# A change to a kernel

A Trainium2 kernel in Tile. Each change is traced through the code before it is run; then its result is given, and at the end why.

## The inputs

From the reference program:

~~~python
D_MODEL = 1024
BATCH = 1
SEQ = 512
DEPTH = 2
DEC_BATCH = 8
DEC_SEQ = 1
PAST_LEN = 4096
PAGE_SIZE = 128
N_META = 16
N_EVEN = (DEPTH + 1) // 2
N_ODD = DEPTH // 2
A_HEADS = 4
A_DK = 128
A_DV = 128
A_W = A_HEADS * A_DK
B_HEADS = 8
B_N = 64
B_W = B_HEADS * B_N
B_DECAY_LORA = 64
B_AAA_LORA = 64
B_GATE_LORA = 128
B_PROJ = 3 * B_W + B_DECAY_LORA + B_AAA_LORA + B_GATE_LORA
EVEN_PROJ = 4 * A_W + B_PROJ
EVEN_MIX = A_W + B_W
RWKV_GN_EPS = 64e-5
C_HEADS = 4
C_DK = 128
C_DV = 256
C_KW = C_HEADS * C_DK
C_VW = C_HEADS * C_DV
C_GATE_LORA = 16
C_GATE_TAU = 16.0
ODD_PROJ = 2 * C_KW + 2 * C_VW + C_GATE_LORA
D_FF = 2816
CHUNK = 32
RMS_EPS = 1e-6
kernel_name = 'hgrn2_rwkv7_gla_macaron_step'
~~~

The reference program's inputs, by name, type and shape:

~~~text
x_prompt: float32 [1, 512, 1024]
x_sample: float32 [8, 1, 1024]
state_hgrn: float32 [1, 8, 4, 128, 128]
state_rwkv: float32 [1, 8, 8, 64, 64]
state_rwkv_shift: float32 [1, 8, 1792]
state_gla: float32 [1, 8, 4, 128, 256]
meta_tokens: float32 [16, 1024]
norm_ffn1: float32 [2, 1024]
ffn1_gate: float32 [2, 1024, 2816]
ffn1_up: float32 [2, 1024, 2816]
ffn1_down: float32 [2, 2816, 1024]
norm_mix: float32 [2, 1024]
even_w_in: float32 [1, 1024, 3840]
hgrn_lb: float32 [1, 512]
hgrn_norm: float32 [1, 512]
rwkv_mu: float32 [1, 1792]
rwkv_w0: float32 [1, 512]
rwkv_w2: float32 [1, 64, 512]
rwkv_a0: float32 [1, 512]
rwkv_a2: float32 [1, 64, 512]
rwkv_g2: float32 [1, 128, 512]
rwkv_kk: float32 [1, 512]
rwkv_ka: float32 [1, 512]
rwkv_rk: float32 [1, 512]
rwkv_ln_w: float32 [1, 512]
rwkv_ln_b: float32 [1, 512]
even_w_out: float32 [1, 1024, 1024]
odd_w_in: float32 [1, 1024, 3088]
gla_gate_up: float32 [1, 16, 512]
gla_gate_b: float32 [1, 512]
gla_norm: float32 [1, 256]
odd_w_out: float32 [1, 1024, 1024]
norm_ffn2: float32 [2, 1024]
ffn2_gate: float32 [2, 1024, 2816]
ffn2_up: float32 [2, 1024, 2816]
ffn2_down: float32 [2, 2816, 1024]
final_norm: float32 [1024]
~~~

## The kernel

This version passes the check below. Parts that the changes do not touch are left out, as marked.

~~~python
import math
from contextlib import ExitStack, contextmanager
from itertools import chain
import numpy as np
import concourse.bass as bass
import concourse.tile as tile
from concourse import mybir
from concourse._compat import with_exitstack
F32 = mybir.dt.float32
F32R = mybir.dt.float32r
U8 = mybir.dt.uint8
AF = mybir.ActivationFunctionType
ALU = mybir.AluOpType
AX = mybir.AxisListType
T = 536
TP = 528
PARTS = [(0, 272), (272, 536)]
NM = 16
NB = 8
D = 1024
NK = 8
DFF = 2816
FT = 22
EPS = 1e-6
GN_EPS = 64e-5
DECAY_C = math.exp(-0.5)
CHUNKS = [(0, 16)] + [(16 + 64 * j, 64) for j in range(8)]
LEVELS = [1, 2, 4, 8, 16, 32, 64]
VECS = [
    ("norm_ffn1", 16), ("norm_mix", 16), ("norm_ffn2", 16), ("final_norm", 8),
    ("hgrn_lb", 4), ("hgrn_norm", 4), ("rwkv_mu", 14), ("rwkv_w0", 4), ("rwkv_a0", 4),
    ("rwkv_kk", 4), ("rwkv_ka", 4), ("rwkv_rk", 4), ("rwkv_ln_w", 4), ("rwkv_ln_b", 4),
    ("gla_gate_b", 4), ("gla_norm", 2),
]
VROW = {}
_r = 0
for _n, _c in VECS:
    VROW[_n] = _r
    _r += _c
NVEC = _r
NT = 6
NBD = 4
HRATE = 0.6
WPRIO = 0
CF_ID, CF_ONE, CF_BONE, CF_MG, CF_II, CF_RM, CF_END = 0, 128, 256, 384, 896, 1152, 1688
CU_R, CU_G, CU_END = 0, 6 * 256, 6 * 256 + 8 * 128
def const_arrays():
    p = np.arange(128)
    h, t = p // 64, p % 64
    same = h[:, None] == h[None, :]
    row, col = t[:, None], t[None, :]
    eye = np.eye(128, dtype=np.float32)
    cf = np.zeros((128, CF_END), np.float32)
    cf[:, CF_ID:CF_ID + 128] = eye
    cf[:, CF_ONE:CF_ONE + 128] = 1.0
    cf[:, CF_BONE:CF_BONE + 128] = same
    up_strict = same & (row < col)
    up_incl = row <= np.arange(64)[None, :]
    cf[:, CF_MG:CF_MG + 512] = np.concatenate(
        [same & (col < row), up_strict, up_incl, up_strict, up_incl], axis=1)
    cf[:, CF_II:CF_II + 256] = np.concatenate([eye, eye], axis=1)
    rm = np.ones((T,), np.float32)
    for c0, _ in CHUNKS:
        rm[c0] = 0.0
    rm[TP:] = 0.0
    cf[:, CF_RM:CF_RM + T] = rm[None, :]
    cu = np.zeros((128, CU_END), np.float32)
    for i, b in enumerate(LEVELS[:6]):
        low = same & (row // (2 * b) == col // (2 * b)) & ((row // b) % 2 == 1) & ((col // b) % 2 == 0)
        cu[:, CU_R + 256 * i:CU_R + 256 * i + 256] = np.concatenate([low, low.T], axis=1)
    s, u = p[:, None], p[None, :]
    cu[:, CU_G:CU_G + 128] = s == u
    for i, b in enumerate(LEVELS):
        m = (s // (2 * b) == u // (2 * b)) & ((u // b) % 2 == 1) & ((s // b) % 2 == 0)
        cu[:, CU_G + 128 * (i + 1):CU_G + 128 * (i + 2)] = m
    return cf, cu
@with_exitstack
def trunk(ctx, tc, A, O):
    nc = tc.nc
    P = 128
    cnt = [0]
    def til(pool, shape, tag, dt=F32, bufs=None):
        cnt[0] += 1
        kw = {} if bufs is None else {"bufs": bufs}
        return pool.tile(shape, dt, tag=tag, name=f"{tag}_{cnt[0]}", **kw)
    cst = ctx.enter_context(tc.tile_pool(name="cst", bufs=1))
    act = ctx.enter_context(tc.tile_pool(name="act", bufs=1))
    wpool = ctx.enter_context(tc.tile_pool(name="wpool", bufs=3))
    dram = ctx.enter_context(tc.tile_pool(name="dram", bufs=2, space=bass.MemoryType.DRAM))
    rings = {}
    @contextmanager
    def psum(**sizes):
        with ExitStack() as es:
            for tag, n in sizes.items():
                rings[tag] = es.enter_context(tc.tile_pool(name=f"ps{tag}", bufs=n, space=bass.MemoryType.PSUM))
            yield
    def bank(tag="m"):
        return til(rings[tag], [P, 512], tag)
    cf = til(cst, [P, CF_END], "cf")
    cu = til(cst, [P, CU_END], "cu", U8)
    ident = cf[:, CF_ID:CF_ID + P]
    ones = cf[:, CF_ONE:CF_ONE + P]
    bones = cf[:, CF_BONE:CF_BONE + P]
# ... lines 104 to 110 left out
    def vec(name, i):
        r = VROW[name] + i
        return vcol[:, r:r + 1]
    def wide(lhsT, rhs, fn, parts=PARTS, tag="m"):
        for a, b in parts:
            ps = bank(tag)
            nc.tensor.matmul(ps[:, :b - a], lhsT, rhs[:, a:b], start=True, stop=True)
            fn(ps[:, :b - a], slice(a, b))
    X = {}
    npool = ctx.enter_context(tc.tile_pool(name="npool", bufs=1))
    def sum_to_rstd(acc, scale, lhs, out):
        wide(lhs, acc, lambda ps, sl: nc.scalar.activation(out[:, sl], ps, AF.Sqrt, bias=epst[:, 0:1], scale=scale))
        nc.vector.reciprocal(out, out)
    def squares(tiles):
        acc = None
        for ap in tiles:
            if acc is None:
                acc = til(npool, [P, T], "acc")
                nc.scalar.activation(acc, ap, AF.Square)
            else:
                sq = til(npool, [P, T], "sq")
                nc.scalar.activation(sq, ap, AF.Square)
                nc.vector.tensor_add(acc, acc, sq)
        return acc
    def norm_split(name, l, sl=slice(0, T)):
        for k in range(NK):
            g = vec(name, 8 * l + k)
            x = X['x'][:, k, sl]
            nc.scalar.activation(hh[:, k, sl], x, AF.Copy, scale=g)
            nc.vector.scalar_tensor_tensor(hl[:, k, sl], x, g, hh[:, k, sl].bitcast(F32), ALU.mult, ALU.subtract)
    def norm_rstd():
        acc = squares([X['x'][:, k] for k in range(NK)])
        rstd = til(npool, [P, T], "rstd", bufs=2)
        sum_to_rstd(acc, 1.0 / D, ones, rstd)
        return rstd
    def norm_in(name, l):
        norm_split(name, l)
        return norm_rstd()
    def unit(w, r0, c0, nk):
        raw = til(wpool, [P, NK, P], "raw", bufs=2)
        hi = til(wpool, [P, NK, P], "whi", F32R, bufs=2)
        lo = til(wpool, [P, NK, P], "wlo", F32R, bufs=2)
        nc.sync.dma_start(raw[:, :nk], w[r0:r0 + nk * P, c0:c0 + P].rearrange("(k p) m -> p k m", p=P))
        with tc.high_priority(WPRIO):
            nc.scalar.copy(hi[:, :nk], raw[:, :nk])
            nc.vector.tensor_sub(lo[:, :nk], raw[:, :nk], hi[:, :nk].bitcast(F32))
        return hi, lo
    def dense(u, nk, rh, rl, fn, parts=PARTS):
        hi, lo = u
        for a, b in parts:
            ps = bank("d")
            o = ps[:, :b - a]
            for k in range(nk):
                h, l = rh(k)[:, a:b], rl(k)[:, a:b]
                nc.tensor.matmul(o, hi[:, k], h, start=(k == 0), stop=False)
                nc.tensor.matmul(o, hi[:, k], l, start=False, stop=False)
                nc.tensor.matmul(o, lo[:, k], h, start=False, stop=(k == nk - 1))
            fn(o, slice(a, b))
    def proj(w, c0, fn, parts=PARTS, u=None):
        dense(u or unit(w, 0, c0, NK), NK, lambda k: hh[:, k], lambda k: hl[:, k], fn, parts)
    def scaled(out, rstd):
        return lambda ps, sl: nc.vector.tensor_mul(out[:, sl], ps, rstd[:, sl])
    def ffn(l, pre, rstd, first=None, done=None):
        wg, wu, wd = A[f"{pre}_gate"][l], A[f"{pre}_up"][l], A[f"{pre}_down"][l]
        with tc.tile_pool(name="ffn", bufs=2) as fp:
            for k0, k1 in ((0, 8), (8, 16), (16, 22)):
# ... lines 177 to 191 left out
                for m in range(NK):
                    def add(ps, sl, xv=X['x'][:, m]):
                        nc.vector.scalar_tensor_tensor(xv[:, sl], ps, 0.5, xv[:, sl], ALU.mult, ALU.add)
                    dense(unit(wd, 128 * k0, 128 * m, nk), nk, lambda k: hid[k][0], lambda k: hid[k][1], add)
                    if done is not None and k1 == FT:
                        done(m)
    def mix_out(w, part):
        for m in range(NK):
            xv = X['x'][:, m]
            proj(w, 128 * m, lambda ps, sl: nc.vector.tensor_add(xv[:, sl], ps, xv[:, sl]), [part])
            yield
    def gla_core(hp, q, k, f, vs, emit_o, s_out, hb):
        nv = len(vs)
        W = 128 * nv
        acc = til(hp, [P, 4, P], "acc", bufs=hb)
# ... lines 207 to 261 left out
        S = [None]
# ... lines 263 to 267 left out
        for c in range(4):
            pkc = bank()
            nc.tensor.matmul(pkc[:, :W], ktm[:, c], vt[:, c], start=True, stop=True)
            s2 = til(hp, [P, W], "S", bufs=5 * hb)
            nc.vector.scalar_tensor_tensor(s2, S[-1], dch[:, c:c + 1], pkc[:, :W], ALU.mult, ALU.add)
            S.append(s2)
        nc.sync.dma_start(s_out, S[-1])
        yield
        for i in range(nv):
            vsl = slice(128 * i, 128 * i + 128)
# ... lines 278 to 282 left out
            for c in range(4):
                nc.tensor.matmul(ov[:, c], vt[:, c, vsl], acc[:, c], start=True, stop=False)
                nc.tensor.matmul(ov[:, c], S[c + 1][:, vsl], q[:, NM + P * c:NM + P * c + P], start=False, stop=True)
            emit_o(i, oc, slice(NM, TP))
            yield
    def gla_step(hp, q, k, f, vs, emit_o, st_in, st_out, hb, nb):
        nv = len(vs)
        W = 128 * nv
        vtm = til(hp, [NB, W], "vsm", bufs=hb)
        pv = bank()
        for i in range(nv):
            nc.tensor.transpose(pv[0:NB, 128 * i:128 * i + 128], vs[i][:, TP:T], ident)
        nc.scalar.copy(vtm, pv[0:NB, :W])
        dv = til(dram, [NB, W], f"dv{nv}")
        nc.sync.dma_start(dv, vtm)
        dvf = dv.rearrange("b w -> (b w)")
        po = bank()
        for b0 in range(0, NB, nb):
            full = [P, nb, W]
            bs = slice(TP + b0, TP + b0 + nb)
            vb = til(hp, full, "vb", bufs=hb)
            nc.sync.dma_start(vb.rearrange("p b w -> p (b w)"), dvf[b0 * W:(b0 + nb) * W].partition_broadcast(P))
            st = til(hp, full, "st", bufs=hb)
            nc.sync.dma_start(st, st_in[b0:b0 + nb].rearrange("b k v -> k b v"))
            nc.gpsimd.tensor_mul(vb, vb, k[:, bs].unsqueeze(2).to_broadcast(full))
            nc.vector.tensor_mul(st, st, f[:, bs].unsqueeze(2).to_broadcast(full))
            nc.vector.tensor_add(st, st, vb)
            nc.sync.dma_start(st_out[b0:b0 + nb].rearrange("b k v -> k b v"), st)
            for b in range(nb):
                for i in range(nv):
                    c = NB * i + b0 + b
                    nc.tensor.matmul(po[:, c:c + 1], st[:, b, 128 * i:128 * i + 128],
                                     q[:, TP + b0 + b:TP + b0 + b + 1], start=True, stop=True)
            yield
        for i in range(nv):
            emit_o(i, po[:, NB * i:NB * i + NB], slice(TP, T))
    def even_mixer(rstd, xd, left):
        w_in = A["even_w_in"][0]
        c0 = 2048
        right = ExitStack()
        mx = right.enter_context(tc.tile_pool(name="mx", bufs=1, side="right"))
        g2 = til(mx, [P, 512], "g2")
        lg = til(mx, [P, T], "lg")
        shl = til(mx, [P, 14, 9], "shl")
        R = [dict(sl=til(mx, [P, 4, T], f"sl{p}"), r=til(mx, [P, T], f"r{p}"), wc=til(mx, [P, 9], f"wc{p}"))
             for p in range(4)]
        oa = [til(mx, [P, T], f"oa{h}") for h in range(4)]
        nc.scalar.dma_start(g2, A["rwkv_g2"][0])
        with psum(d=4, m=4):
            with tc.tile_pool(name="etmp", bufs=1, side="right") as tmp:
                rwkv_in(tmp, rstd, w_in, c0, g2, lg, shl, R)
        with psum(d=2, m=2, w=4):
            pb = right.enter_context(tc.tile_pool(name="pb", bufs=1, side="right"))
            he = ExitStack()
            hp = he.enter_context(tc.tile_pool(name="hp", bufs=1))
            th = hgrn_thread(hp, rstd, w_in, oa)
            tw = waves(pb, R)
            state = {"h": True}
            late = None
            credit = 0.0
            def late_steps():
                hgrn_norm(oa)
                yield
                for p in range(4):
                    yield from rpost(pb, p, R[p], g2, lg, 0)
            xp = None
            for w in tw:
                if state["h"]:
                    credit += HRATE
                    while credit >= 1.0 and state["h"]:
                        credit -= 1.0
                        if next(th, None) is None:
                            state["h"] = False
                            he.close()
                            xp = left.enter_context(tc.tile_pool(name="xp1", bufs=1))
                            enter(xp, xd)
                elif w >= 6:
                    if late is None:
                        late = late_steps()
                    next(late, None)
            if state["h"]:
                for _ in th:
                    pass
                he.close()
                xp = left.enter_context(tc.tile_pool(name="xp1", bufs=1))
                enter(xp, xd)
            if late is None:
                late = late_steps()
            for _ in late:
                pass
            for p in (0, 2):
                gens = [rpost(pb, i, R[i], g2, lg, 1) for i in (p, p + 1)]
                while gens:
                    gens = [g for g in gens if next(g, 0) is None]
            for part in PARTS:
                for _ in mix_out(A["even_w_out"][0], part):
                    pass
                norm_split("norm_ffn2", 0, slice(*part))
        right.close()
    def hgrn_norm(oa):
        acc = squares(oa)
        ro = til(npool, [P, T], "rstd", bufs=2)
        sum_to_rstd(acc, 1.0 / 512, ones, ro)
        for k in range(4):
            nc.vector.tensor_mul(oa[k], oa[k], ro)
            gcol = vec("hgrn_norm", k)
            nc.scalar.activation(hh[:, k], oa[k], AF.Copy, scale=gcol)
            nc.vector.scalar_tensor_tensor(hl[:, k], oa[k], gcol, hh[:, k].bitcast(F32), ALU.mult, ALU.subtract)
    def hgrn_thread(hp, rstd, w_in, oa):
        lb = til(hp, [P, 4], "lb")
        oml = til(hp, [P, 4], "oml")
        l4 = vcol[:, VROW["hgrn_lb"]:VROW["hgrn_lb"] + 4]
        pe = til(hp, [P, 4], "pe")
        nc.vector.tensor_sub(pe, l4, l4)
        nc.scalar.activation(pe, pe, AF.Exp)
        rs = til(hp, [P, 4], "rs")
        nc.vector.reciprocal(rs, pe)
        nc.vector.tensor_mul(pe, pe, rs)
        nc.vector.tensor_sub(lb, pe, pe)
        nc.vector.tensor_scalar(oml, lb, -1.0, 1.0, ALU.mult, ALU.add)
        for h in range(4):
            q = til(hp, [P, T], "hq")
            proj(w_in, 128 * h, lambda ps, sl: nc.vector.scalar_tensor_tensor(
                q[:, sl], ps, 128.0 ** -0.5, rstd[:, sl], ALU.mult, ALU.mult))
            yield 1
            f = til(hp, [P, T], "hf")
            k = til(hp, [P, T], "hk")
            proj(w_in, 512 + 128 * h, scaled(f, rstd))
            nc.scalar.activation(k, f, AF.Sigmoid, scale=-1.0)
            nc.scalar.activation(f, f, AF.Sigmoid)
            nc.vector.tensor_scalar(f, f, oml[:, h:h + 1], lb[:, h:h + 1], ALU.mult, ALU.add)
            nc.scalar.activation(k, k, AF.Copy, scale=oml[:, h:h + 1])
            yield 1
            v = til(hp, [P, T], "hv")
            proj(w_in, 1024 + 128 * h, scaled(v, rstd))
            sv = til(hp, [P, T], "dlev", bufs=1)
            nc.scalar.activation(sv, v, AF.Sigmoid)
            nc.vector.tensor_mul(v, v, sv)
            yield 1
            ga = oa[h]
            proj(w_in, 1536 + 128 * h, scaled(ga, rstd))
            nc.scalar.activation(ga, ga, AF.Sigmoid)
            yield 1
            def emit_o(i, ps, sl):
                nc.vector.tensor_mul(oa[h][:, sl], ps, oa[h][:, sl])
            gens = [gla_step(hp, q, k, f, [v], emit_o, A["state_hgrn"][0, :, h], O["hgrn_sample"][0, :, h], 1, 4),
                    gla_core(hp, q, k, f, [v], emit_o, O["hgrn_prompt"][0, 0, h], 1)]
            while gens:
                gens = [g for g in gens if next(g, 0) is None]
                yield 1
    def rwkv_in(tmp, rstd, w_in, c0, g2, lg, shl, R):
        def tt():
            return til(tmp, [P, T], "t", bufs=NT)
        w2a2 = til(tmp, [P, 512], "w2a2")
        nc.scalar.dma_start(w2a2[0:64], A["rwkv_w2"][0])
        nc.scalar.dma_start(w2a2[64:128], A["rwkv_a2"][0])
        lw = til(tmp, [P, T], "lw")
        shp = til(tmp, [P, 14, NB], "shp")
        pst = bank()
        for m in range(14):
            if m % 4 == 0:
                shr = til(tmp, [NB, 512], "t", bufs=NT)
                w = min(512, 1792 - P * m)
                nc.scalar.dma_start(shr[:, :w], A["state_rwkv_shift"][0, :, P * m:P * m + w])
            nc.tensor.transpose(pst[:, NB * m:NB * m + NB], shr[:, P * (m % 4):P * (m % 4) + P], ident[0:NB, 0:NB])
        nc.scalar.copy(shp, pst[:, :14 * NB].rearrange("p (m b) -> p m b", b=NB))
        def shifted(m, out):
            pb = til(tmp, [P, T + 1], "pb", bufs=2)
            nc.gpsimd.memset(pb[:, 0:1], 0.0)
            proj(w_in, c0 + 128 * m, scaled(pb[:, 1:T + 1], rstd))
            nc.scalar.copy(shl[:, m], pb[:, TP:T + 1])
            df = tt()
            nc.gpsimd.tensor_sub(df[:, 0:TP], pb[:, 0:TP], pb[:, 1:TP + 1])
            nc.gpsimd.tensor_sub(df[:, TP:T], shp[:, m], pb[:, TP + 1:T + 1])
            nc.vector.scalar_tensor_tensor(out, df, vec("rwkv_mu", m), pb[:, 1:T + 1], ALU.mult, ALU.add)
        def prep(p):
            Q = R[p]
            r, bt, k, v, at, wc = Q["r"], Q["sl"][:, 0], Q["sl"][:, 1], Q["sl"][:, 2], Q["sl"][:, 3], Q["wc"]
            ws = til(tmp, [P, NB], "ws", bufs=2)
            shifted(p, r)
            shifted(4 + p, k)
            shifted(8 + p, v)
            ch = slice(128 * p, 128 * p + 128)
            sg = tt()
            wide(w2a2[0:64, ch], lw[0:64],
                 lambda ps, sl: nc.scalar.activation(sg[:, sl], ps, AF.Sigmoid, bias=vec("rwkv_w0", p)))
            a = tt()
            wide(w2a2[64:128, ch], lw[64:128],
                 lambda ps, sl: nc.scalar.activation(a[:, sl], ps, AF.Sigmoid, bias=vec("rwkv_a0", p)))
            sq = tt()
            nc.scalar.activation(sq, k, AF.Square, scale=vec("rwkv_kk", p))
            nm = tt()
            wide(bones, sq, lambda ps, sl: nc.scalar.activation(nm[:, sl], ps, AF.Sqrt))
            nc.vector.tensor_scalar_max(nm, nm, 1e-12)
            nc.vector.reciprocal(nm, nm)
            nc.vector.scalar_tensor_tensor(nm, k, vec("rwkv_kk", p), nm, ALU.mult, ALU.mult)
            cum = tt()
            nc.vector.tensor_tensor_scan(cum, rmask, sg, 0.0, ALU.mult, ALU.add)
            nc.vector.tensor_sub(sg, cum, sg)
            nc.scalar.activation(sg, sg, AF.Exp, scale=-DECAY_C)
            nc.vector.scalar_tensor_tensor(at, nm, -1.0, sg, ALU.mult, ALU.mult)
            w = sg
            nc.scalar.activation(w, cum, AF.Exp, scale=-DECAY_C)
            nc.scalar.activation(cum, cum, AF.Exp, scale=DECAY_C)
            nc.scalar.copy(ws, w[:, TP:T])
            nc.scalar.copy(wc[:, 0:1], w[:, 15:16])
            nc.scalar.copy(wc[:, 1:9], w[:, 16:TP].rearrange("p (c t) -> p c t", t=64)[:, :, 63])
            nc.gpsimd.memset(w[:, TP:T], 1.0)
            nc.gpsimd.memset(cum[:, TP:T], 1.0)
            nc.vector.tensor_mul(bt, nm, a)
            nc.vector.tensor_mul(bt, bt, cum)
            nc.vector.tensor_scalar(a, a, -1.0, vec("rwkv_ka", p), ALU.add, ALU.mult)
            nc.vector.scalar_tensor_tensor(k, a, 1.0, k, ALU.add, ALU.mult)
            nc.vector.tensor_mul(k, k, cum)
            nc.vector.tensor_mul(r, r, w)
            return ws
        def rsample(p, ws):
            Q = R[p]
            r, bt, k, v, at = Q["r"], Q["sl"][:, 0], Q["sl"][:, 1], Q["sl"][:, 2], Q["sl"][:, 3]
            sm = til(tmp, [NB, 5, P], "smp")
            p1, p2 = bank(), bank()
            srcs = [at[:, TP:T], ws, bt[:, TP:T], k[:, TP:T], r[:, TP:T]]
            for i, s in enumerate(srcs):
                dst = p1[0:NB, 128 * i:128 * i + 128] if i < 4 else p2[0:NB, 0:128]
                nc.tensor.transpose(dst, s, ident)
            nc.scalar.copy(sm[:, 0:4], p1[0:NB, :].rearrange("b (v c) -> b v c", v=4))
            nc.scalar.copy(sm[:, 4], p2[0:NB, 0:128])
            dr = til(dram, [2, 5, NB, 64], "dr")
            for h in range(2):
                nc.sync.dma_start(dr[h].rearrange("v b j -> b v j"), sm[:, :, 64 * h:64 * h + 64])
            def bc(i):
                t = til(tmp, [P, NB, 64], "u", bufs=3)
                for h in range(2):
                    src = dr[h, i].rearrange("b j -> (b j)").partition_broadcast(64)
                    nc.sync.dma_start(t[64 * h:64 * h + 64].rearrange("p b j -> p (b j)"), src)
                return t
            full = [P, NB, 64]
            st = til(tmp, full, "u", bufs=3)
            nc.sync.dma_start(st, A["state_rwkv"][0, :, 2 * p:2 * p + 2].rearrange("b h i j -> (h i) b j"))
            sa = til(tmp, [P, NB], "ssa", bufs=2)
            m = bc(0)
            nc.gpsimd.tensor_mul(m, st, m)
            nc.vector.tensor_reduce(sa, m, AX.X, ALU.add)
            w_ = bc(1)
            nc.gpsimd.tensor_mul(st, st, w_)
            b_ = bc(2)
            nc.gpsimd.tensor_mul(b_, b_, sa.unsqueeze(2).to_broadcast(full))
            nc.gpsimd.tensor_add(st, st, b_)
            k_ = bc(3)
            nc.gpsimd.tensor_mul(k_, k_, v[:, TP:T].unsqueeze(2).to_broadcast(full))
            nc.gpsimd.tensor_add(st, st, k_)
            nc.sync.dma_start(O["rwkv_sample"][0, :, 2 * p:2 * p + 2].rearrange("b h i j -> (h i) b j"), st)
            r_ = bc(4)
            nc.gpsimd.tensor_mul(r_, st, r_)
            nc.vector.tensor_reduce(at[:, TP:T], r_, AX.X, ALU.add)
        shifted(12, lw)
        shifted(13, lg)
        nc.scalar.activation(lw[0:64], lw[0:64], AF.Tanh)
        nc.scalar.activation(lg, lg, AF.Sigmoid)
        W = {}
        for p in range(4):
            W[p] = prep(p)
            if p > 0:
                rsample(p - 1, W[p - 1])
        rsample(3, W[3])
        for g in range(4):
            ms = range(4 * g, min(4 * g + 4, 14))
            psh = bank()
            for i, m in enumerate(ms):
                nc.tensor.transpose(psh[0:9, 128 * i:128 * i + 128], shl[:, m], ident)
            sho = til(tmp, [9, 512], "t", bufs=NT)
            w = 128 * len(ms)
            nc.scalar.copy(sho[:, :w], psh[0:9, :w])
            nc.sync.dma_start(O["shift_prompt"][0, :, 512 * g:512 * g + w], sho[0:1, :w])
            nc.sync.dma_start(O["shift_sample"][0, :, 512 * g:512 * g + w], sho[1:9, :w])
    def waves(pool, R):
        bd = []
        for i in range(NBD):
            b_ = til(pool, [P, 576], f"bd{i}")
            nc.gpsimd.memset(b_, 0.0)
            bd.append(b_)
        nu = [0]
        S = [None, None]
        sfin = []
        def stage_g(d, ci, U):
            t0, n = CHUNKS[ci]
            U["gm"] = til(pool, [P, 2, 512], "gm", bufs=3)
            U["tm"] = til(pool, [P, 2, 384], "tm", bufs=3)
            U["xx"] = til(pool, [P, 2, 256], "xx", bufs=3)
            U["bd"] = []
            for i in range(2):
                Q = R[2 * d + i]
                b_ = bd[nu[0] % NBD]
                nu[0] += 1
                U["bd"].append(b_)
                for h in range(2):
                    hs = slice(64 * h, 64 * h + 64)
                    dst = b_[hs, 0:512].rearrange("p (v c) -> p v c", v=4)[:, :, 64 * h:64 * h + n]
                    nc.vector.tensor_copy(dst, Q["sl"][hs, :, t0:t0 + n])
                nc.scalar.copy(b_[:, 512:512 + n], Q["r"][:, t0:t0 + n])
                g = bank("w")
                nc.tensor.matmul(g[:, 0:128], b_[:, 384:512], b_[:, 0:128], start=True, stop=True)
                nc.tensor.matmul(g[:, 128:320], b_[:, 0:128], b_[:, 384:576], start=True, stop=True)
                nc.tensor.matmul(g[:, 320:512], b_[:, 128:256], b_[:, 384:576], start=True, stop=True)
                nc.vector.tensor_mul(U["gm"][:, i], g, maskg)
                pt = bank("w")
                for v in range(3):
                    nc.tensor.transpose(pt[:, 128 * v:128 * v + 128], b_[:, 128 * v:128 * v + 128], ident)
                nc.scalar.copy(U["tm"][:, i], pt[:, :384])
            nc.scalar.copy(U["xx"], eye2.unsqueeze(1).to_broadcast([P, 2, 256]))
            nc.vector.copy_predicated(U["xx"], lmask(0), U["gm"][:, :, 0:256])
        def lmask(li):
            return cu[:, CU_R + 256 * li:CU_R + 256 * li + 256].unsqueeze(1).to_broadcast([P, 2, 256])
        def lev_t(U):
            pt = bank("w")
            U["t1"] = til(pool, [P, 2, P], "t1", bufs=2)
            for i in range(2):
                nc.tensor.matmul(pt[:, 128 * i:128 * i + 128], U["gm"][:, i, 128:256], U["xx"][:, i, 0:128],
                                 start=True, stop=True)
            nc.scalar.copy(U["t1"], pt[:, 0:256].rearrange("p (u c) -> p u c", u=2))
        def lev_d(U, li, last):
            pd = bank("w").rearrange("p (u c) -> p u c", u=2)
            xx, t1 = U["xx"], U["t1"]
            for i in range(2):
                if not last:
                    nc.tensor.matmul(pd[:, i, 0:128], xx[:, i, 128:256], t1[:, i], start=True, stop=True)
                nc.tensor.matmul(pd[:, i, 128:256], t1[:, i], xx[:, i, 128:256], start=True, stop=True)
            sl = slice(128, 256) if last else slice(0, 256)
            nc.vector.copy_predicated(xx[:, :, sl], lmask(li)[:, :, sl], pd[:, :, sl])
        def st_p(d, ci, U):
            pp = bank("w")
            first = S[d] is None
            for i in range(2):
                o = pp[:, 128 * i:128 * i + 128]
                nc.tensor.matmul(o, U["gm"][:, i, 320:448], U["tm"][:, i, 256:384], start=True, stop=first)
                if not first:
                    nc.tensor.matmul(o, U["bd"][i][:, 384:512], S[d][:, i], start=False, stop=True)
            U["pp"] = til(pool, [P, 2, P], "pp", bufs=2)
            nc.scalar.copy(U["pp"], pp[:, 0:256].rearrange("p (u c) -> p u c", u=2))
        def st_sa(d, ci, U):
            ps = bank("w")
            for i in range(2):
                nc.tensor.matmul(ps[:, 128 * i:128 * i + 128], U["xx"][:, i, 128:256], U["pp"][:, i],
                                 start=True, stop=True)
            U["sa"] = til(pool, [P, 2, P], "sa", bufs=2)
            nc.scalar.copy(U["sa"], ps[:, 0:256].rearrange("p (u c) -> p u c", u=2))
# ... lines 629 to 644 left out
        def st_y(d, ci, U):
# ... lines 646 to 648 left out
            for i in range(2):
                Q = R[2 * d + i]
# ... lines 651 to 654 left out
                nc.tensor.matmul(o, U["sa"][:, i], U["gm"][:, i, 256:256 + n], start=False, stop=True)
# ... lines 656 to 658 left out
        for w in range(10):
            A_, B_ = [], []
# ... lines 661 to 683 left out
        for d in range(2):
            for i in range(2):
# ... lines 686 to 691 left out
                nc.sync.dma_start(O["rwkv_prompt"][0, 0, 2 * p:2 * p + 2].rearrange("h i j -> (h i) j"), so)
    def rpost(pool, p, Q, g2, lg, part):
        a, b = PARTS[part]
        n = b - a
        r, k, v, y = (z[:, a:b] for z in (Q["r"], Q["sl"][:, 1], Q["sl"][:, 2], Q["sl"][:, 3]))
        def tt():
            return til(pool, [P, 272], "t", bufs=4)[:, :n]
        def over(lhsT, rhs, fn):
            wide(lhsT, rhs, lambda ps, sl: fn(ps), [(0, n)], "w")
# ... lines 701 to 703 left out
        sq = tt()
# ... lines 705 to 717 left out
    def odd_mixer(rstd, xd, left):
        w_in = A["odd_w_in"][0]
        with ExitStack() as es:
            mx = es.enter_context(tc.tile_pool(name="gx", bufs=1, side="right"))
            hp = es.enter_context(tc.tile_pool(name="gp", bufs=1, side="right"))
# ... lines 723 to 727 left out
            proj(w_in, 2048, scaled(gd, rstd))
            def gproj(h):
                q = til(mx, [P, T], "hq", bufs=4)
                proj(w_in, 128 * h, lambda ps, sl: nc.vector.scalar_tensor_tensor(
                    q[:, sl], ps, 128.0 ** -0.5, rstd[:, sl], ALU.mult, ALU.mult))
                yield 1
                f = til(mx, [P, T], "hf", bufs=4)
                e = til(mx, [P, T], "og", bufs=2)
                gb = vec("gla_gate_b", h)
                def gate(ps, sl):
                    nc.scalar.activation(e[:, sl], ps, AF.Abs, bias=gb)
                    nc.vector.tensor_scalar(f[:, sl], ps, gb, 0.0, ALU.add, ALU.min)
                wide(gup[:, 128 * h:128 * h + 128], gd[0:16], gate)
                nc.scalar.activation(e, e, AF.Exp, scale=-1.0)
                nc.scalar.activation(e, e, AF.Ln, bias=1.0)
                nc.vector.tensor_sub(f, f, e)
                nc.scalar.activation(f, f, AF.Exp, scale=1.0 / 16.0)
                k = til(mx, [P, T], "hk", bufs=4)
                proj(w_in, 512 + 128 * h, scaled(k, rstd))
                yield 1
                vs = []
                for i in range(2):
                    v = til(mx, [P, T], f"hv{i}", bufs=4)
                    proj(w_in, 1024 + 256 * h + 128 * i, scaled(v, rstd))
                    vs.append(v)
                    yield 1
                H[h] = q, k, f, vs
            def gcore(h):
                q, k, f, vs = H[h]
                def emit_o(i, ps, sl):
                    nc.scalar.copy(oall[:, 2 * h + i, sl], ps)
                return (gla_step(hp, q, k, f, vs, emit_o, A["state_gla"][0, :, h], O["gla_sample"][0, :, h], 2, 2),
                        gla_core(hp, q, k, f, vs, emit_o, O["gla_prompt"][0, 0, h], 2))
            sog = {}
            def gates(hs):
                for h in hs:
                    for i in range(2):
                        og = til(mx, [P, T], "og", bufs=2)
                        proj(w_in, 2064 + 256 * h + 128 * i, scaled(og, rstd))
                        s = til(mx, [P, T], "sog", bufs=8)
                        nc.scalar.activation(s, og, AF.Silu)
                        sog[2 * h + i] = s
                        yield 1
            def gpost(h, part):
                sl = slice(*part)
                n = part[1] - part[0]
                sq = [til(mx, [P, 272], "gsq", bufs=4)[:, :n] for _ in range(2)]
                for i in range(2):
                    nc.scalar.activation(sq[i], oall[:, 2 * h + i, sl], AF.Square)
                nc.vector.tensor_add(sq[0], sq[0], sq[1])
                ro = sq[1]
                wide(ones, sq[0], lambda ps, _: nc.scalar.activation(ro, ps, AF.Sqrt, bias=epst[:, 0:1],
                                                                    scale=1.0 / 256), [(0, n)])
                nc.vector.reciprocal(ro, ro)
                for i in range(2):
                    k = 2 * h + i
                    o = oall[:, k, sl]
                    nc.vector.tensor_mul(o, o, ro)
                    nc.vector.scalar_tensor_tensor(o, o, vec("gla_norm", i), sog[k][:, sl], ALU.mult, ALU.mult)
            def split(h, part):
                sl = slice(*part)
                for k in (2 * h, 2 * h + 1):
                    nc.scalar.copy(hh[:, k, sl], oall[:, k, sl])
                    nc.vector.tensor_sub(hl[:, k, sl], oall[:, k, sl], hh[:, k, sl].bitcast(F32))
            def drain(*gens):
                gens = list(gens)
                while gens:
                    gens = [g for g in gens if next(g, "end") != "end"]
            H = {}
            drain(gproj(0))
            drain(gproj(1))
            drain(*gcore(0), *gcore(1), chain(gproj(2), gproj(3)))
            drain(*gcore(2), *gcore(3), gates([0, 1]))
            for part in PARTS:
                gpost(0, part)
                gpost(1, part)
            drain(gates([2, 3]))
            for part in PARTS:
                gpost(2, part)
                gpost(3, part)
                for h in range(4):
                    split(h, part)
        xp = left.enter_context(tc.tile_pool(name="xp2", bufs=1))
        enter(xp, xd)
        with psum(d=4, m=4):
            for part in PARTS:
                for _ in mix_out(A["odd_w_out"][0], part):
                    pass
                norm_split("norm_ffn2", 1, slice(*part))
    def leave(left):
        xd = til(dram, [P, NK, T], "xd", bufs=2)
        nc.sync.dma_start(xd, X['x'])
        left.close()
        return xd
    def enter(xp, xd):
        X['x'] = til(xp, [P, NK, T], "xT")
        nc.sync.dma_start(X['x'], xd)
    def load(ld):
        nc.sync.dma_start(cf[:, 0:256], A["cf"][:, 0:256])
        xrows = []
        for j in range(5):
            n = 128 if j < 4 else 24
            xr = til(ld, [P, D], "xr", bufs=5)
            if j == 0:
                nc.sync.dma_start(xr[0:16], A["meta_tokens"])
                nc.sync.dma_start(xr[16:128], A["x_prompt"][0, 0:112])
            elif j < 4:
                nc.sync.dma_start(xr, A["x_prompt"][0, 128 * j - 16:128 * j + 112])
            else:
                nc.sync.dma_start(xr[0:16], A["x_prompt"][0, 496:512])
                nc.sync.dma_start(xr[16:24], A["x_sample"].rearrange("b o d -> (b o) d"))
            xrows.append((xr, n))
        first = unit(A["ffn1_gate"][0], 0, 0, NK)
        vrow = til(ld, [P, P], "vrow")
        for name, rows in VECS:
            r = VROW[name]
            src = A[name]
            if len(src.shape) == 1:
                v2 = src.rearrange("(r c) -> r c", c=P)
            else:
                v2 = src.rearrange("l (r c) -> (l r) c", c=P)
            nc.scalar.dma_start(vrow[r:r + rows], v2)
        nc.vector.memset(epst[:, 0:1], EPS)
        nc.vector.memset(epst[:, 1:2], GN_EPS)
        ss = til(ld, [P, 5], "ss")
        rstd = til(npool, [P, T], "rstd", bufs=2)
        for j, (xr, n) in enumerate(xrows):
            sq = til(ld, [P, D], "sqr", bufs=2)
            nc.scalar.activation(sq[0:n], xr[0:n], AF.Square, accum_out=ss[0:n, j:j + 1])
            for g in range(2):
                pt = bank()
                ptv = pt.rearrange("p (k c) -> p k c", k=4)
                for i in range(4):
                    k = 4 * g + i
                    nc.tensor.transpose(ptv[:, i, :n], xr[0:n, 128 * k:128 * k + 128], ident[0:n, 0:n])
                dst = X['x'][:, 4 * g:4 * g + 4, 128 * j:128 * j + n]
                nc.vector.tensor_copy(dst, ptv[:, :, :n])
        pv = bank()
        nc.tensor.transpose(pv[:, :NVEC], vrow[0:NVEC, :], ident[0:NVEC, 0:NVEC])
# ... lines 867 to 880 left out
    xp = left.enter_context(tc.tile_pool(name="xp0", bufs=1))
    X['x'] = til(xp, [P, NK, T], "xT")
    with psum(d=4, m=4):
        with tc.tile_pool(name="ld", bufs=1) as ld:
            first, rstd = load(ld)
        with tc.tile_pool(name="ld2", bufs=1) as ld:
# ... lines 887 to 890 left out
        rstd = norm_in("norm_mix", 0)
# ... lines 892 to 896 left out
        rstd = norm_in("norm_mix", 1)
        xd = leave(left)
    odd_mixer(rstd, xd, left)
    with psum(d=4, m=4):
        with tc.tile_pool(name="fin", bufs=1, side="right") as fin:
# ... lines 902 to 939 left out
_INS = ["x_prompt", "x_sample", "state_hgrn", "state_rwkv", "state_rwkv_shift", "state_gla", "meta_tokens",
# ... lines 941 to 944 left out
_OUTS = [("y_prompt", (1, 512, 1024)), ("y_sample", (8, 1, 1024)), ("hgrn_prompt", (1, 1, 4, 128, 128)),
# ... lines 946 to 948 left out
def kernel(**inputs):
# ... lines 950 to 957 left out
    for name in _INS + ["cf", "cu"]:
        a = cf if name == "cf" else cu if name == "cu" else _np.ascontiguousarray(inputs[name])
        arrays[f"in_{name}_dram"] = a
        ins[name] = nc.dram_tensor(f"in_{name}_dram", a.shape, _mybir.dt.from_np(a.dtype), kind="ExternalInput").ap()
    for i, (name, shape) in enumerate(_OUTS):
        outs[name] = nc.dram_tensor(f"out_{i}_dram", shape, _mybir.dt.float32, kind="ExternalOutput").ap()
# ... lines 964 to 968 left out
~~~

## The check

Each version is built for the chip and then run in the instruction-level simulator with its race detector on. The run must end, and the outputs must be finite and agree with the reference within bounds. A version can fail by a data race, a semaphore race, a deadlock, NaN or inf, wrong values, a read of memory that it has not written, or a refusal by the build. The simulator fills memory that was never written with NaN and refuses most reads of bytes that still belong to an earlier tile. Tile gives a tile its slot at its first write; tiles of one tag take their slots in the order in which the code first writes them, while other ready work may be reordered; a deadlock over slots is found when the kernel is built.

## Change 1, to the kernel above

~~~diff
--- before.py
+++ after.py
@@ -41,7 +41,10 @@
 NT = 6
 NBD = 4
 HRATE = 0.6
-WPRIO = 0
+OSTEP = 8
+ORATE = 0.75
+WPRIO = 60
+RS = 1
 CF_ID, CF_ONE, CF_BONE, CF_MG, CF_II, CF_RM, CF_END = 0, 128, 256, 384, 896, 1152, 1688
 CU_R, CU_G, CU_END = 0, 6 * 256, 6 * 256 + 8 * 128
 def const_arrays():
@@ -324,18 +327,20 @@
         g2 = til(mx, [P, 512], "g2")
         lg = til(mx, [P, T], "lg")
         shl = til(mx, [P, 14, 9], "shl")
-        R = [dict(sl=til(mx, [P, 4, T], f"sl{p}"), r=til(mx, [P, T], f"r{p}"), wc=til(mx, [P, 9], f"wc{p}"))
+        R = [dict(sl=til(mx, [P, 4, T], f"sl{p}"), r=til(mx, [P, T], f"r{p}"), wc=til(mx, [P, 9], f"wc{p}"),
+                  ws=til(mx, [P, NB], f"ws{p}"))
              for p in range(4)]
         oa = [til(mx, [P, T], f"oa{h}") for h in range(4)]
         nc.scalar.dma_start(g2, A["rwkv_g2"][0])
+        he = ExitStack()
+        hp = he.enter_context(tc.tile_pool(name="hp", bufs=1))
+        th = hgrn_thread(hp, rstd, w_in, oa)
         with psum(d=4, m=4):
             with tc.tile_pool(name="etmp", bufs=1, side="right") as tmp:
-                rwkv_in(tmp, rstd, w_in, c0, g2, lg, shl, R)
+                rwkv_in(tmp, rstd, w_in, c0, g2, lg, shl, R, th)
         with psum(d=2, m=2, w=4):
             pb = right.enter_context(tc.tile_pool(name="pb", bufs=1, side="right"))
-            he = ExitStack()
-            hp = he.enter_context(tc.tile_pool(name="hp", bufs=1))
-            th = hgrn_thread(hp, rstd, w_in, oa)
+            th = chain(rsample(R[3], 3, lambda i: til(npool, [P, T], ("acc", "sq")[i])), th) if RS else th
             tw = waves(pb, R)
             state = {"h": True}
             late = None
@@ -430,7 +435,7 @@
             while gens:
                 gens = [g for g in gens if next(g, 0) is None]
                 yield 1
-    def rwkv_in(tmp, rstd, w_in, c0, g2, lg, shl, R):
+    def rwkv_in(tmp, rstd, w_in, c0, g2, lg, shl, R, th):
         def tt():
             return til(tmp, [P, T], "t", bufs=NT)
         w2a2 = til(tmp, [P, 512], "w2a2")
@@ -455,13 +460,15 @@
             nc.gpsimd.tensor_sub(df[:, 0:TP], pb[:, 0:TP], pb[:, 1:TP + 1])
             nc.gpsimd.tensor_sub(df[:, TP:T], shp[:, m], pb[:, TP + 1:T + 1])
             nc.vector.scalar_tensor_tensor(out, df, vec("rwkv_mu", m), pb[:, 1:T + 1], ALU.mult, ALU.add)
+        def rows_in(p):
+            Q = R[p]
+            shifted(p, Q["r"])
+            shifted(4 + p, Q["sl"][:, 1])
+            shifted(8 + p, Q["sl"][:, 2])
         def prep(p):
             Q = R[p]
             r, bt, k, v, at, wc = Q["r"], Q["sl"][:, 0], Q["sl"][:, 1], Q["sl"][:, 2], Q["sl"][:, 3], Q["wc"]
-            ws = til(tmp, [P, NB], "ws", bufs=2)
-            shifted(p, r)
-            shifted(4 + p, k)
-            shifted(8 + p, v)
+            ws = Q["ws"]
             ch = slice(128 * p, 128 * p + 128)
             sg = tt()
             wide(w2a2[0:64, ch], lw[0:64],
@@ -495,56 +502,19 @@
             nc.vector.scalar_tensor_tensor(k, a, 1.0, k, ALU.add, ALU.mult)
             nc.vector.tensor_mul(k, k, cum)
             nc.vector.tensor_mul(r, r, w)
-            return ws
-        def rsample(p, ws):
-            Q = R[p]
-            r, bt, k, v, at = Q["r"], Q["sl"][:, 0], Q["sl"][:, 1], Q["sl"][:, 2], Q["sl"][:, 3]
-            sm = til(tmp, [NB, 5, P], "smp")
-            p1, p2 = bank(), bank()
-            srcs = [at[:, TP:T], ws, bt[:, TP:T], k[:, TP:T], r[:, TP:T]]
-            for i, s in enumerate(srcs):
-                dst = p1[0:NB, 128 * i:128 * i + 128] if i < 4 else p2[0:NB, 0:128]
-                nc.tensor.transpose(dst, s, ident)
-            nc.scalar.copy(sm[:, 0:4], p1[0:NB, :].rearrange("b (v c) -> b v c", v=4))
-            nc.scalar.copy(sm[:, 4], p2[0:NB, 0:128])
-            dr = til(dram, [2, 5, NB, 64], "dr")
-            for h in range(2):
-                nc.sync.dma_start(dr[h].rearrange("v b j -> b v j"), sm[:, :, 64 * h:64 * h + 64])
-            def bc(i):
-                t = til(tmp, [P, NB, 64], "u", bufs=3)
-                for h in range(2):
-                    src = dr[h, i].rearrange("b j -> (b j)").partition_broadcast(64)
-                    nc.sync.dma_start(t[64 * h:64 * h + 64].rearrange("p b j -> p (b j)"), src)
-                return t
-            full = [P, NB, 64]
-            st = til(tmp, full, "u", bufs=3)
-            nc.sync.dma_start(st, A["state_rwkv"][0, :, 2 * p:2 * p + 2].rearrange("b h i j -> (h i) b j"))
-            sa = til(tmp, [P, NB], "ssa", bufs=2)
-            m = bc(0)
-            nc.gpsimd.tensor_mul(m, st, m)
-            nc.vector.tensor_reduce(sa, m, AX.X, ALU.add)
-            w_ = bc(1)
-            nc.gpsimd.tensor_mul(st, st, w_)
-            b_ = bc(2)
-            nc.gpsimd.tensor_mul(b_, b_, sa.unsqueeze(2).to_broadcast(full))
-            nc.gpsimd.tensor_add(st, st, b_)
-            k_ = bc(3)
-            nc.gpsimd.tensor_mul(k_, k_, v[:, TP:T].unsqueeze(2).to_broadcast(full))
-            nc.gpsimd.tensor_add(st, st, k_)
-            nc.sync.dma_start(O["rwkv_sample"][0, :, 2 * p:2 * p + 2].rearrange("b h i j -> (h i) b j"), st)
-            r_ = bc(4)
-            nc.gpsimd.tensor_mul(r_, st, r_)
-            nc.vector.tensor_reduce(at[:, TP:T], r_, AX.X, ALU.add)
         shifted(12, lw)
         shifted(13, lg)
         nc.scalar.activation(lw[0:64], lw[0:64], AF.Tanh)
         nc.scalar.activation(lg, lg, AF.Sigmoid)
-        W = {}
-        for p in range(4):
-            W[p] = prep(p)
+        def sample(p):
+            for _ in rsample(R[p], p, lambda i: til(tmp, [P, T], f"u{i}", bufs=(1, 2)[i])):
+                pass
+        rows_in(0)
+        for p in range(3):
+            rows_in(p + 1)
+            prep(p)
             if p > 0:
-                rsample(p - 1, W[p - 1])
-        rsample(3, W[3])
+                sample(p - 1)
         for g in range(4):
             ms = range(4 * g, min(4 * g + 4, 14))
             psh = bank()
@@ -555,6 +525,59 @@
             nc.scalar.copy(sho[:, :w], psh[0:9, :w])
             nc.sync.dma_start(O["shift_prompt"][0, :, 512 * g:512 * g + w], sho[0:1, :w])
             nc.sync.dma_start(O["shift_sample"][0, :, 512 * g:512 * g + w], sho[1:9, :w])
+        next(th)
+        prep(3)
+        next(th)
+        sample(2)
+        next(th)
+        next(th)
+        if not RS:
+            sample(3)
+    def rsample(Q, p, buf):
+        r, bt, k, v, at = Q["r"], Q["sl"][:, 0], Q["sl"][:, 1], Q["sl"][:, 2], Q["sl"][:, 3]
+        full = [P, NB, 64]
+        srcs = [at[:, TP:T], Q["ws"], bt[:, TP:T], k[:, TP:T], r[:, TP:T]]
+        dr = til(dram, [2, 5, NB, 64], "dr")
+        for v0, v1 in ((0, 4), (4, 5)):
+            n = v1 - v0
+            ps = bank()
+            for i in range(n):
+                nc.tensor.transpose(ps[0:NB, 128 * i:128 * i + 128], srcs[v0 + i], ident)
+            sm = buf(0)[0:NB, :128 * n].rearrange("b (v c) -> b v c", v=n)
+            nc.scalar.copy(sm, ps[0:NB, :128 * n].rearrange("b (v c) -> b v c", v=n))
+            for h in range(2):
+                nc.sync.dma_start(dr[h, v0:v1].rearrange("v b j -> b v j"), sm[:, :, 64 * h:64 * h + 64])
+        yield 1
+        def vec3(i):
+            return buf(i)[:, :512].rearrange("p (b j) -> p b j", b=NB)
+        def bc(i):
+            t = vec3(1)
+            for h in range(2):
+                src = dr[h, i].rearrange("b j -> (b j)").partition_broadcast(64)
+                nc.sync.dma_start(t[64 * h:64 * h + 64].rearrange("p b j -> p (b j)"), src)
+            return t
+        st = vec3(0)
+        nc.sync.dma_start(st, A["state_rwkv"][0, :, 2 * p:2 * p + 2].rearrange("b h i j -> (h i) b j"))
+        m = bc(0)
+        nc.gpsimd.tensor_mul(m, st, m)
+        sa = Q["ws"]
+        nc.vector.tensor_reduce(sa, m, AX.X, ALU.add)
+        yield 1
+        w_ = bc(1)
+        nc.gpsimd.tensor_mul(st, st, w_)
+        yield 1
+        b_ = bc(2)
+        nc.gpsimd.tensor_mul(b_, b_, sa.unsqueeze(2).to_broadcast(full))
+        nc.gpsimd.tensor_add(st, st, b_)
+        yield 1
+        k_ = bc(3)
+        nc.gpsimd.tensor_mul(k_, k_, v[:, TP:T].unsqueeze(2).to_broadcast(full))
+        nc.gpsimd.tensor_add(st, st, k_)
+        yield 1
+        nc.sync.dma_start(O["rwkv_sample"][0, :, 2 * p:2 * p + 2].rearrange("b h i j -> (h i) b j"), st)
+        r_ = bc(4)
+        nc.gpsimd.tensor_mul(r_, st, r_)
+        nc.vector.tensor_reduce(at[:, TP:T], r_, AX.X, ALU.add)
     def waves(pool, R):
         bd = []
         for i in range(NBD):
@@ -795,18 +818,37 @@
                     gens = [g for g in gens if next(g, "end") != "end"]
             H = {}
             drain(gproj(0))
-            drain(gproj(1))
-            drain(*gcore(0), *gcore(1), chain(gproj(2), gproj(3)))
-            drain(*gcore(2), *gcore(3), gates([0, 1]))
-            for part in PARTS:
-                gpost(0, part)
-                gpost(1, part)
-            drain(gates([2, 3]))
-            for part in PARTS:
-                gpost(2, part)
-                gpost(3, part)
-                for h in range(4):
-                    split(h, part)
+            fill = chain(gproj(1), gates([0]), gproj(2), gates([1]), gproj(3), gates([2, 3]))
+            live = {}
+            credit = 0.0
+            done = 0
+            t = 0
+            while done < 4:
+                if t % OSTEP == 0 and t // OSTEP < 4:
+                    h = t // OSTEP
+                    while h not in H:
+                        next(fill)
+                    live[h] = list(gcore(h))
+                for h in list(live):
+                    live[h] = [g for g in live[h] if next(g, "end") != "end"]
+                    if not live[h]:
+                        del live[h]
+                        done += 1
+                        if done == 4:
+                            for _ in fill:
+                                pass
+                        while 2 * h + 1 not in sog:
+                            next(fill)
+                        for part in PARTS:
+                            gpost(h, part)
+                            if done == 4:
+                                for g in range(4):
+                                    split(g, part)
+                credit += ORATE
+                while credit >= 1.0:
+                    credit -= 1.0
+                    next(fill, None)
+                t += 1
         xp = left.enter_context(tc.tile_pool(name="xp2", bufs=1))
         enter(xp, xd)
         with psum(d=4, m=4):
~~~

### Trace

1. The hunks, in order.
 - Constants: `WPRIO` goes from 0 to 60. `OSTEP=8`, `ORATE=0.75` and `RS=1` are new.
 - `even_mixer`: each `R[p]` gains `ws` [128,8] in `mx`. Pool `hp` and generator `th` are made before the first `psum`. `th` is passed to `rwkv_in`, and later `rsample(R[3], 3, ...)` on npool tags `acc`/`sq` is chained in front of it.
 - `rwkv_in`: `rows_in(p)` is split off `prep(p)`. Tags `ws`, `smp`, `u`, `ssa` leave `tmp`; `u0` (1 slot) and `u1` (2 slots), [128,536], come in. Four `next(th)` calls surround `prep(3)` and `sample(2)`.
 - `rsample` becomes a generator with a `buf` argument, one `m` bank at a time, and `ws` reused as `sa`.
 - `odd_mixer`: the `drain` sequence becomes a staggered loop over `fill` and `live`.

2. `WPRIO`: it boosts the two instructions that make `whi` and `wlo` from `raw`, each with two slots. Could an early copy take a slot out of turn? Tags are first written in code order, and the copy still depends on the `raw` DMA and on release of the slot two units back. Those releases come from matmuls already placed in code. The boost itself adds no dependency. A cycle would need an older matmul to depend on the newer weights, and none does.

3. Space in the even phase: does `hp` beside `etmp` fit?
 - `etmp` now: `t` 6×2144=12864, `w2a2` 2048, `lw` 2144, `shp` 448, `pb` 2×2148=4296, `u0`+`u1` 3×2144=6432. That is 28232 bytes before padding.
 - Pool `pb`, which already shared SBUF with `hp` and `mx`: `bd` 9216, `gm` 12288, `tm` 9216, `xx` 6144, `t1`/`pp`/`sa` 6144, `t` 4352. That is 47360 at least.
 - The new overlap is the smaller one. `mx` grows by 4×32 bytes. Full headroom cannot be formed, but growth is 128 bytes beside the old peak.

4. Pool order: `hp` lies on the default side, `etmp` and `pb` on the right. `etmp` closes before `pb` opens, and `he.close()` still precedes `xp1`. `hp` now outlives the first `psum`. Does `th` keep a bank over that boundary? Its first four yields follow complete `proj` calls, each ending in an evacuation by `fn`. `bank` looks up `rings[tag]` at the call, so later calls use the new rings. No bank crosses.

5. Coverage of rows:
 - `rows_in(0)`.
 - p=0: `rows_in(1)`, `prep(0)`.
 - p=1: `rows_in(2)`, `prep(1)`, `sample(0)`.
 - p=2: `rows_in(3)`, `prep(2)`, `sample(1)`.
 - Then `prep(3)` and `sample(2)`; pair 3 is sampled in the waves phase.

 `shl` columns 0 to 11 come from these rows, 12 and 13 from the two earlier `shifted` calls, all before the `psh` transposes. `lw` is tanh'd before `prep(0)`. Every reader follows its writer.

6. Tag `t`, six slots: `prep` takes `sg`, `a`, `sq`, `nm`, `cum`, at most five alive. `df` and `sho` are each consumed at once. In order: `prep(2)` five, `sho` four, `prep(3)` five. A `sho` write needs only `shl` and a bank, so slots return without any later tile being needed. No cycle.

7. `rsample` slots: in `tmp`, `u0` serves `sm` for v 0..3, then `sm` for v 4, then `st`.
 - Trip one: four transposes into `ps[0:8, 0:512]`, a copy to [8,4,64·2], two DMAs to `dr[h,0:4]`.
 - Trip two: one transpose, copy [8,1,128], DMAs to `dr[h,4:5]`, shapes [8,1,64] on both sides.
 - `st` waits for those DMAs. `u1` serves `m`, `w_`, `b_`, `k_`, `r_`, each dead before the second after it is needed.
 - With npool's single `sq` slot, each `bc` waits for the previous consumer, which sits earlier in code and needs nothing later.

 All ten `dr` pieces [2,5,8,64] are written before a `bc` reads them. The Trainium skill says same-queue DMAs are not ordered, so the completion wait matters; Tile emits it from the tile's access history.

8. Unwritten bytes: `sm` reads only partitions 0:8 and the 128·n columns that were copied. `vec3` tiles are written over all 128 partitions and 512 columns, `bc` through two 64-partition DMAs. The remaining 24 columns are never read. Nothing stale is read.

9. `ws` as `sa`: the transpose of `Q["ws"]` comes first in code, then `tensor_reduce` overwrites it. The write-after-read is tracked. The next readers of `sa` want the reduction. The decay vector is read again only as `bc(1)` from `dr`. GpSimd operands are SBUF throughout, as the skill's ban on PSUM there requires.

10. `rsample(R[3])` beside waves: it touches columns 528:536 of `sl` and `r`. Chunks end at 16+448+64=528. `rpost` part 0 covers 0:272, and part 1 (272:536) runs after `th` is finished, either in the loop or by `for _ in th`. Are `acc`/`sq` wanted by another user meanwhile? `hgrn_norm` calls `squares` only in `late_steps`, which starts when `state["h"]` is false; that follows the chain's end. All yields are 1, so the `None` test is not tripped early. Some lines of `waves` are left out.

11. `hh`/`hl`: `hgrn_norm` rewrites them only after the last `proj` of `th`, as `late` follows `th`. Closed.

12. `odd_mixer` loop, `fill`: `gproj` yields four times; `H[h]` is set on the fifth advance.
 - t=0: `gcore(0)` starts, `H[0]` set by `drain(gproj(0))`.
 - t=8: credit has given 6 advances, so `H[1]` is set at the fifth.
 - t=16: 12 advances; `gproj(1)` 4 yields and `gates([0])` 2 make 6, `gproj(2)` reaches 10, and the eleventh sets `H[2]`.
 - t=24: 18 advances, `H[3]` set at the seventeenth.

 The `while h not in H` loops therefore never exhaust `fill`. For `2*h+1 not in sog`, key 7 is set before the last yield of `gates`, so no StopIteration arises.

13. Slots in `gp`: many tags have `hb=2`, such as `acc`. Could three cores be alive at once, so that core 2's `acc` waits on core 0 while core 0's next `m` bank is queued behind core 2's? That would need `gla_core` to last past 16 advances. `gla_step` lasts five. The printed tail of `gla_core` yields 1+2 times; its middle is left out, with seven levels in `LEVELS`. Seven plus a few gives about a dozen, below 16, but the count is not printed. The `po` bank of a step lives five trips, so two steps no longer overlap.

14. Short tags: `og` (2 slots) is shared by `e` and the gate's `og`, each used up before a yield. `sog` has 8 tiles in 8 slots, `hq`/`hf`/`hk`/`hv` 4 each. `gsq` is used and dropped inside `gpost`.

15. Completion: `gpost(h)` runs when both generators of h are gone, so `oall[:, 2h:2h+2]` is written in full. At `done == 4`, `fill` is drained first, hence every `proj` reading the old `hh` precedes `split` in code. Both parts are split after the last `gpost` of that part, and the other heads were finished earlier. `mix_out` then reads the `hh` rows one part at a time. Values match the old order.

16. Forecast: no certain fault appears. The riskiest new overlap is three heads in two-slot tags, which only an unprinted yield count could cause. The riskiest printed access is `rsample(R[3])` on npool slots and sample columns during the waves; it is closed by `late` starting only after `state["h"]` is false and by chunks ending at 528. A pass is the likelier result, with a slot deadlock as the remaining doubt.

Verdict before the run: it passes the check (chance of passing: 80 in 100).

### Result

The version passed the check.

## Why change 1 passed

A near version read memory that it had not written, or went out of bounds:

~~~text
RuntimeError: Attempt to read data for sbuf tensor oa1_525_4380 (id: 375) accessed memory that's uninitialized
~~~

From that version to this one:

~~~diff
--- before.py
+++ after.py
@@ -548,5 +548,5 @@
             for h in range(2):
                 nc.sync.dma_start(dr[h, v0:v1].rearrange("v b j -> b v j"), sm[:, :, 64 * h:64 * h + 64])
-        yield
+        yield 1
         def vec3(i):
             return buf(i)[:, :512].rearrange("p (b j) -> p b j", b=NB)
@@ -563,16 +563,16 @@
         sa = Q["ws"]
         nc.vector.tensor_reduce(sa, m, AX.X, ALU.add)
-        yield
+        yield 1
         w_ = bc(1)
         nc.gpsimd.tensor_mul(st, st, w_)
-        yield
+        yield 1
         b_ = bc(2)
         nc.gpsimd.tensor_mul(b_, b_, sa.unsqueeze(2).to_broadcast(full))
         nc.gpsimd.tensor_add(st, st, b_)
-        yield
+        yield 1
         k_ = bc(3)
         nc.gpsimd.tensor_mul(k_, k_, v[:, TP:T].unsqueeze(2).to_broadcast(full))
         nc.gpsimd.tensor_add(st, st, k_)
-        yield
+        yield 1
         nc.sync.dma_start(O["rwkv_sample"][0, :, 2 * p:2 * p + 2].rearrange("b h i j -> (h i) b j"), st)
         r_ = bc(4)
~~~

The easiest place to break was the consumer in `even_mixer`: `if next(th, None) is None:` takes a yielded `None` as the end of the chain. It then sets `state["h"] = False`, runs `he.close()` and enters `xp1`. The change chains `rsample(R[3], ...)` in front of `hgrn_thread`, so every yield of `rsample` meets that test. `yield 1` keeps it right. The rule comes from the code: a bare `yield` gives `None`.

In the near version the first bare `yield`, after the `dr` DMAs, would end the chain at once. By then `rwkv_in` had advanced `th` four times: q, then f and k, then v, then `ga = oa[h]` for head 0. So `oa[0]` had been written, without the `emit_o` product. Heads 1 to 3 never ran, and `for _ in th` was skipped because the flag was false. `late_steps` then called `hgrn_norm(oa)`, whose `squares(oa)` reads `oa[0]` and next `oa[1]`. The message names exactly `oa1`. The rest of pair 3's sample update would also have been lost.

The bare yields inside `gla_step` do no harm: `hgrn_thread` keeps a generator while `next(g, 0) is None`, and `odd_mixer` keeps one while `next(g, "end") != "end"`.

On a chip. No chip run of this version is shown, and a pass in the simulator leaves that open.

The trace in hindsight. The forecast was right. Step 10 decided it: "All yields are 1, so the `None` test is not tripped early" is the line the near version breaks, though the trace gave it one sentence and the closing step named the sample columns and `late` instead. Recounted: 28232 (before padding) and 47360 bytes, chunks ending at 528, 6, 12 and 18 fill advances, five advances of `gla_step`. Step 13 rested on unprinted lines of `gla_core` and guessed "about a dozen" yields; step 3 left the full SBUF total open. The pass settles that the build found no slot deadlock and enough space, but not the yield count itself.

To carry over. When a generator is chained in front of another, check what each of its yields gives against the consumer's end test: with `next(th, None) is None`, a bare `yield` drops all the work behind it.
